# A change to a kernel

A Trainium2 kernel in raw Bass. Each change is traced through the code before it is run; then its result is given, and at the end why.

## The inputs

From the reference program:

~~~python
D_MODEL = 1024
BATCH = 1
SEQ = 512
DEPTH = 2
CHUNK = 64
N_MIXERS = 2
GLA_HEADS = 4
GLA_DK = D_MODEL // 2
GLA_DV = D_MODEL
GLA_DK_HEAD = GLA_DK // GLA_HEADS
GLA_DV_HEAD = GLA_DV // GLA_HEADS
GLA_GATE_RANK = 16
GLA_GATE_TAU = 16.0
GLA_IN_WIDTH = 2 * GLA_DK + 2 * GLA_DV + GLA_GATE_RANK
ATT_HEADS = 16
ATT_HEAD_DIM = D_MODEL // ATT_HEADS
LEFT_CHUNKS = 8
BAND = (LEFT_CHUNKS + 1) * CHUNK
MAX_REL = 128
N_REL = 2 * MAX_REL + 1
D_FF = 4 * D_MODEL
DEEPNORM_ALPHA = (2.0 * DEPTH) ** 0.25
DEEPNORM_BETA = (8.0 * DEPTH) ** -0.25
LN_EPS = 1e-5
RMS_EPS = 1e-6
NEG_INF = -1e30
N_GLA_LAYERS = (DEPTH + 1) // 2
N_ATT_LAYERS = DEPTH // 2
HGRN_HEADS = 4
HGRN_KEY = 128
HGRN_VAL = 128
HGRN_KW = HGRN_HEADS * HGRN_KEY
HGRN_VW = HGRN_HEADS * HGRN_VAL
HGRN_CHUNK = 64
POOL_WINDOWS = (2, 4, 8, 16)
POOL_GROUP = 128
POOL_WIDTH = POOL_GROUP * len(POOL_WINDOWS)
FOX_HEADS = 16
FOX_HEAD_DIM = 64
FOX_WIDTH = FOX_HEADS * FOX_HEAD_DIM
FOX_BLOCK = 128
N_ODD = DEPTH // 2
def setup_inputs(seed=0):
    out = dict(first_inputs(seed))
    for name, value in second_inputs(seed + 1).items():
        if name != "x":
            out[name + "_2"] = value
    return out
def setup_inputs(seed=0):
    import zlib
    import numpy as np
    out = dict(_drawn_inputs(seed))
    spreads = {}
    factors = {'gla_b_gk': 6.422,
     'gla_g_norm': 8.0,
     'att_b_in': 7.44,
     'att_rel_bias': 7.17,
     'norm_g_2': 2.943,
     'ada_b_2': 2.992,
     'hgrn_lb_2': 7.488,
     'hgrn_onorm_g_2': 7.82,
     'pool_scale_2': 8.0,
     'fox_qnorm_g_2': 8.0,
     'fox_knorm_g_2': 8.0}
    for name, (base, spread) in spreads.items():
        noise = np.random.default_rng([zlib.crc32(name.encode()), seed]).standard_normal(out[name].shape)
        drawn = base * np.exp(spread * noise) if base else spread * noise
        out[name] = __import__('jax').numpy.asarray(drawn.astype(out[name].dtype))
    for name, factor in factors.items():
        out[name] = (out[name] * factor).astype(out[name].dtype)
    return out
~~~

## The kernel

This version passes the check below. Parts that the changes do not touch are left out, as marked.

~~~python
from contextlib import ExitStack
import concourse.bass as bass
from concourse import mybir
F32 = mybir.dt.float32
F32R = mybir.dt.float32r
U32 = mybir.dt.uint32
ALU = mybir.AluOpType
ACT = mybir.ActivationFunctionType
AX = mybir.AxisListType.X
P = 128
SEQ = 512
D = 1024
ST = SEQ // P
KT = D // P
COLS = 512
HK = 4
# ... lines 17 to 40 left out
def build(nc, T, out):
# ... lines 42 to 46 left out
    with ctx:
        banks = ctx.enter_context(nc.psum_tensor("bank", [P, 8, COLS], F32))
        bank = [banks[:, i, :] for i in range(8)]
# ... lines 50 to 60 left out
        ident = sb("ident", [P, P])
        ones = sb("ones", [P, P])
# ... lines 63 to 68 left out
        ctmp = sb("ctmp", [P, 16])
        modcol = sb("modcol", [P, 48])
        scol = sb("scol", [P, KT])
        bcol = sb("bcol", [P, KT])
# ... lines 73 to 87 left out
        def col(name, k=0, n=1):
            return cols[:, ROWS[name] + k:ROWS[name] + k + n]
# ... lines 90 to 135 left out
        def sp_half(sp, j, slot, src, peel=False):
            if not peel:
                sp.wait_ge(lo_made, j - 1)
            sp.dma_start(raw[:, slot], src).then_inc(raw_ld[slot], 16)
# ... lines 140 to 155 left out
        def act_high(act, q, slot, peel=False):
# ... lines 157 to 159 left out
            act.activation(wsp[:, slot, 0], raw[:, slot], ACT.Copy).then_inc(hi_made, 1)
# ... lines 161 to 171 left out
        def first_half(pe, j, kind, free, free_at, ts, before={}):
# ... lines 173 to 183 left out
        def pe_tile(pe, out_ap, slot, k, kk, t, kind, start, stop, low_x=None):
            for n, (a, b) in enumerate([(0, 0), (0, 1), (1, 0)]):
# ... lines 186 to 194 left out
        def pe_panel(pe, j, bk, kind, free, free_at, ts, first, last, between=None):
            if first:
                first_half(pe, j, kind, free, free_at, ts, {(3, 2): between} if between else {})
            for t, h in LAST_FIRST if last else [(t, h) for h in range(1 if first else 0, 2) for t in range(ST)]:
# ... lines 199 to 208 left out
                elif h == 1:
# ... lines 210 to 238 left out
        def pe_first_x(pe, g):
            pe.wait_ge(x_ld, 16 * g + 16)
            for k in (2 * g, 2 * g + 1):
                if k >= 2:
                    pe.wait_ge(TS["in_gla_in"]["bank_free"], k - 1)
                for t in range(ST):
                    mm = pe.transpose(bank[X_BANK + k % 2][:, t * P:t * P + P], x[:, t, k * P:k * P + P], ident[:, :])
# ... lines 246 to 252 stand in the diff
                pe.wait_ge(s["tok_ready"], 1 + k // HK)
                if k == 0:
                    pe.wait_ge(mod_made, 4)
                elif k in (2, 3):
                    pe.wait_ge(g_sem["g"], ST + k + 1)
                for t in range(ST):
                    mm = pe.transpose(bank[k][:, t * P:t * P + P], gg[:, t, k * P:k * P + P], ident[:, :])
                mm.then_inc(s["tr_done"], 1)
        def pe_transposes_hgrn(pe, ks):
            s = TS["mid_even_out"]
            for k in ks:
                if k in (0, 3, KT - 1):
                    pe.wait_ge(s["tok_ready"], {0: 1, 3: 2, KT - 1: 3}[k])
                elif k == 2:
                    pe.wait_ge(h_sem["pc"], 4)
                at = k * P - 3 * P if 3 <= k < KT - 1 else COLS + min(k, 3) * P
                for t in range(ST):
                    mm = pe.transpose(bank[k][:, t * P:t * P + P], tok[:, t, at:at + P], ident[:, :])
                mm.then_inc(s["tr_done"], 1)
        def pe_transposes_by_tile(pe, ts, need, ahead, between=None):
            s = TS[ts]
            def turn(k, t):
                return pe.transpose(bank[k][:, t * P:t * P + P], tok[:, t, k * P:k * P + P], ident[:, :])
# ... lines 276 to 290 left out
        def act_transposed(act, ts, scale, bias, at_half=None):
            s = TS[ts]
            for k in range(KT):
                if k == HK and at_half:
                    at_half()
# ... lines 296 to 303 stand in the diff
                    act.wait_ge(s["xT_ready"], s["k0"] + k - 1)
                kw = {}
                if scale is not None:
                    kw["scale"] = scale(k)
                if bias is not None:
                    kw["bias"] = bias(k)
                act.activation(u32[:, k % 2], src[:, :], ACT.Identity, **kw).then_inc(s["u_made"], 1)
                act.activation(xT[:, 0, k], src[:, :], ACT.Identity, **kw).then_inc(s["bank_free"], 1)
# ... lines 312 to 323 left out
        def dchain(dve, ins):
            ins.then_inc(dve_step, 1)
            dcount[0] += 1
            dve.wait_ge(dve_step, dcount[0])
        def achain(act, ins):
            ins.then_inc(act_step, 1)
            acount[0] += 1
            act.wait_ge(act_step, acount[0])
        def sp_ff(sp, l, ada, rows):
# ... lines 333 to 358 left out
            for r, row in enumerate(rows):
# ... lines 360 to 458 left out
        def act_ff(act, l):
# ... lines 460 to 469 left out
            def high(m, h):
                for t in range(4):
                    act.wait_ge(s["sq_done"], 4 * m + t + 1)
                    act.activation(h[:, 0, t], h32[l][:, t], ACT.Copy).then_inc(s["hhi_done"], 1)
# ... lines 474 to 497 left out
        def dve_ff(dve, l, cb, layers, gate, ln_at, before_pair, affine):
# ... lines 499 to 514 left out
            def add(i, n, peel=False):
                c = slice(n * COLS, n * COLS + COLS)
                for t in range(ST):
# ... lines 518 to 524 left out
                    else:
                        dve.wait_ge(s["acc_done"], 8 * i - 8 + 4 * n + t + 1)
                        ins = dve.tensor_tensor(y, bank[4 + t][:, :], y, ALU.add)
# ... lines 528 to 575 left out
            dve.sem_inc(x_new, 1)
# ... lines 577 to 590 left out
        def dve_mod_tile(dve, acc, w, k, c, ld, ld_at, used, done):
# ... lines 592 to 594 left out
            else:
                dve.wait_ge(used, done)
                ins = dve.scalar_tensor_tensor(acc, w, c, acc, ALU.mult, ALU.add)
            ins.then_inc(used, 1)
        def pe_modcols(pe, acc, blocks, bk, done, wrap=6 * KT, at=0):
            for b in blocks:
                a = b % wrap * P
                mm = pe.matmul(bank[bk][:, at + b:at + b + 1], acc[:, a:a + P], ones[:, 0:1], start=True, stop=True)
            if done:
                mm.then_inc(done, 1)
# ... lines 605 to 649 left out
        def act_rms(act, name, t):
# ... lines 651 to 653 left out
            for c in halves_of_last(t):
                act.activation(tok[:, t, c], x[:, t, c], ACT.Copy, scale=rms[:, t:t + 1]).then_inc(TS["in_" + name]["tok_ready"], 1)
# ... lines 656 to 658 left out
        def dve_w16_split(dve, pad, done):
            dchain(dve, dve.memset(pad[:, :, :, :].bitcast(F32), 0.0))
            dchain(dve, dve.tensor_copy(pad[:, 0, :, 0:GLA_R], w16[:, :, :]))
            dve.sem_inc(done, 1)
            dve.tensor_tensor(pad[:, 1, :, 0:GLA_R], w16[:, :, :], pad[:, 0, :, 0:GLA_R].bitcast(F32), ALU.subtract)\
               .then_inc(done, 1)
        def dve_residual(dve, l, tiles):
            for t in tiles:
                dchain(dve, dve.tensor_tensor(x[:, t], tok[:, t], lnrow[l][:, 0], ALU.mult))
                ins = dve.tensor_tensor(x[:, t], x[:, t], lnrow[l][:, 1], ALU.add)
                dchain(dve, ins)
            if t == ST - 1:
                dve.sem_inc(x_new, 1)
# ... lines 672 to 675 left out
        X_BANK, SUM_BANK = 4, 6
# ... lines 677 to 687 left out
        acc0 = tok[:, :, :].rearrange("p s d -> p (s d)")
        gcum = sb("gcum", [P, 2, SEQ], where=g_ctx)
        gAT = sb("gAT", [P, 2, ST, P], where=g_ctx)
# ... lines 691 to 788 left out
        cumd = nc.dram_tensor("cumd", (HEADS, SEQ), F32, kind="Internal").ap()
        x_ld, w16_ld, gk2_ld, gate_ld, ln_ld = (sem(n) for n in ("x_ld", "w16_ld", "gk2_ld", "gate_ld", "ln_ld"))
        vtr_done, cols_made, esil_done = (sem(n) for n in ("vtr_done", "cols_made", "esil_done"))
        ada0_ld = [sem(f"ada0_ld{i}") for i in range(RING)]
        ada0_used = sem("ada0_used")
        mod_done, mod_made, lohi_made, gkT_done = sem("mod_done"), sem("mod_made"), sem("lohi_made"), sem("gkT_done")
# ... lines 795 to 816 left out
        def gla_pe(pe):
            s = g_sem
            free = TS["in_gla_in"]["bank_free"]
            def piece(i):
                seq, (t, h) = 2 + i // 8, PIECE[i % 8]
                if h == 0:
# ... lines 823 to 825 left out
                    elif before // 4 % 2 == 0:
# ... lines 827 to 830 left out
                    if t == 0:
                        low_ready(pe, base["gla_in"] + 2 * seq + h, k)
                    mm = pe_tile(pe, bank[GLA_D + t % 2][:, :], h, k, HK * h + k, t, "N", h == 0 and k == 0, h == 1 and k == HK - 1)
                if t == 3:
                    mm.then_inc(w_used, 1)
# ... lines 836 to 842 stand in the diff
                        mm = pe.matmul(bank[GLA_S][0:2 * GLA_R, :], lohi[:, k].rearrange("p b r -> p (b r)"), xT[:, a, k, :],
                                       start=(k == 0 and a == 0), stop=(k == KT - 1 and a == 1))
                mm.then_inc(gkT_done, 1)
            def gate_logits(h):
                if h == 0:
# ... lines 848 to 851 left out
            def turned(h):
# ... lines 853 to 855 left out
                for c in range(ST):
                    mm = pe.transpose(bank[GLA_S][:, c * P:c * P + P], gke[:, h % 2, c * P:c * P + P], ident[:, :])
                mm.then_inc(s["keT"], 1)
            def scores(h):
                pe.wait_ge(s["qk"], 4 * h + 4)
                pe.wait_ge(s["keTs"], h + 1)
                for b, kk, qq in ((0, gkf[:, h % 2], gq[:, h]), (1, gkb[:, h % 2], gqb[:, h % 2])):
                    for c in range(ST):
                        cc = slice(c * P, c * P + P)
                        mm = pe.matmul(bank[GLA_S + b][:, cc], kk[:, cc], qq[:, cc], start=True, stop=True)
                mm.then_inc(s["a"], 1)
            def chunk_states(h, part):
# ... lines 868 to 875 left out
                for n in range(4 * part, min(4 * part + 4, NC - 1)):
                    pp = slice((n % 2) * CH, (n % 2) * CH + CH)
# ... lines 878 to 880 left out
            def output(h):
# ... lines 882 to 885 left out
                for c in range(ST):
                    mm = pe.matmul(gla_o(h, c), gAT[:, h % 2, c, :], gv[:, c, h * GLA_DV:h * GLA_DV + GLA_DV], start=True, stop=False,
                                   skip_group_check=True)
                    for n in (2 * c, 2 * c + 1):
                        if n == 0:
                            continue
                        r = slice((n % 2) * CH, (n % 2) * CH + CH)
                        mm = pe.matmul(gla_o(h, c)[r, :], gq[:, h, n * CH:n * CH + CH], gst[:, n, :], start=False,
                                       stop=True, skip_group_check=True)
                mm.then_inc(s["o"], 1)
            ts = TS["in_gla_in"]
# ... lines 897 to 910 left out
            for h in range(2):
                for t in range(ST):
                    pe_piece(pe, "gla_in", "in_gla_in", 1, 4, "T", h, t, free, ST)
# ... lines 914 to 916 left out
            for i in range(4 * 8):
# ... lines 918 to 921 left out
                for h, at in enumerate((2, 4, 13, 17)):
                    if i == at:
                        turned(h)
                for h, at in enumerate((3, 5, 15, 20)):
# ... lines 926 to 933 left out
                if i == 22:
                    pe.wait_ge(ada0_used, 6 * KT)
                    pe.wait_ge(s["at"], GLA_H)
                    pe_modrow(pe, acc0, 2 * D, GLA_S, mod_done)
                if i == 23:
                    pe.wait_ge(ada0_used, 10 * KT)
                    pe.wait_ge(mod_made, 2)
                for b in COLUMNS_AT.get(i, ()):
                    mm = pe.matmul(bank[GLA_S][:, b:b + 1], acc0[:, b % (ST * KT) * P:b % (ST * KT) * P + P], ones[:, 0:1], start=True, stop=True)
                    if b == 39:
                        mm.then_inc(mod_done, 1)
                if i == 30:
                    pe.wait_ge(ada0_used, N0)
                    pe.wait_ge(mod_made, 3)
                    pe_modrow(pe, acc0, D, GLA_S, mod_done)
        def gla_act(act):
            s = g_sem
            free = TS["in_gla_in"]["bank_free"]
            def query_key(seq, t):
# ... lines 953 to 955 left out
                act.activation((gq, gk)[seq][:, t], bank[4 * seq + t][:, :], ACT.Copy).then_inc(free, 1)
            def evac(i):
# ... lines 958 to 961 left out
                ps, c = bank[GLA_D + t % 2][:, :], slice((seq - 2) // 2 * COLS, (seq - 2) // 2 * COLS + COLS)
                if seq in (2, 4):
                    act.activation(gv[:, t, c], ps, ACT.Copy).then_inc(free, 1)
                    return
                achain(act, act.activation(gg[:, t, c], ps, ACT.Exp, scale=-1.0))
                achain(act, act.activation(gg[:, t, c], gg[:, t, c], ACT.Ln, bias=1.0))
                act.activation(gg[:, t, c], gg[:, t, c], ACT.Exp, scale=-1.0).then_inc(s["sg"], 1)
            def softplus(h):
# ... lines 970 to 973 left out
                achain(act, act.activation(t, gla_pre(h), ACT.Abs, bias=col("gla_b_gk", h)))
                achain(act, act.activation(t, t, ACT.Exp, scale=-1.0))
# ... lines 976 to 984 left out
            def keys(h):
                act.wait_ge(s["keT"], h + 1)
                act.activation(gke[:, h % 2], bank[GLA_S][:, :], ACT.Copy).then_inc(s["keTs"], 1)
            def squares(h):
                act.wait_ge(s["o"], h + 1)
                for c in range(ST):
                    achain(act, act.activation(gjunk, gla_o(h, c), ACT.Square, accum_out=gss[:, h, c:c + 1]))
# ... lines 992 to 996 left out
            act.activation(gkT[0:2 * GLA_R, :], bank[GLA_S][0:2 * GLA_R, :], ACT.Copy).then_inc(s["gkT"], 1)
# ... lines 998 to 1005 left out
            for i in range(4 * 8):
                for h, at in enumerate((None, None, 4, 6)):
                    if i == at:
                        softplus(h)
                for h, at in enumerate((None, None, 11, 15)):
                    if i == at:
                        exps(h)
                for h, at in enumerate((2, 4, 13, 17)):
                    if i == at:
                        keys(h)
                for h, at in enumerate((12, 19, 28, 31)):
# ... lines 1017 to 1019 left out
                if i % 8 in (5, 7):
                    act_high(act, base["gla_in"] // 2 + 3 + i // 8, i % 8 // 6)
        MODS_AT = (1, 2, 1, 1, 1, 1, 0, 0, 2, 2, 2, 1, 0, 1, 0, 0, 1, 3, 3, 2, 2, 2, 2, 1, 2, 4, 3, 2, 2, 0, 0, 0)
        def gla_dve(dve, modulation):
            s = g_sem
# ... lines 1025 to 1031 stand in the diff
                if h >= 2:
                    dve.wait_ge(s["exps"], 3 * h - 3)
                dchain(dve, dve.tensor_scalar(c, gla_pre(h), col("gla_b_gk", h), 0.0, ALU.add, ALU.min))
                dve.tensor_tensor(c, c, gkf[:, h % 2], ALU.subtract).then_inc(s["la"], 1)
                dve.wait_ge(s["la"], h + 1)
# ... lines 1037 to 1058 left out
            def taken(h):
# ... lines 1060 to 1062 left out
                for r in range(2):
                    pp = slice(r * CH, r * CH + CH)
                    fw = bank[GLA_S][pp, :].rearrange("p (c t) -> p c t", c=ST)[:, :, pp]
                    dchain(dve, dve.tensor_copy(gAT[pp, h % 2, :, pp], fw))
                for r in range(2):
                    pp = slice(r * CH, r * CH + CH)
                    bw = bank[GLA_S + 1][pp, :].rearrange("p (c t) -> p c t", c=ST)[:, :, pp]
                    m = gmask[pp, pp].bitcast(U32).unsqueeze(1).broadcast_to([CH, ST, CH])
                    dchain(dve, dve.copy_predicated(gAT[pp, h % 2, :, pp], m, bw))
                dve.sem_inc(s["at"], 1)
            def states(h, part):
# ... lines 1074 to 1082 left out
                dve.sem_inc(s["state"], 1)
            def gate(n):
                t, c = n % ST, slice(n // ST * COLS, n // ST * COLS + COLS)
                dve.wait_ge(s["sg"], n + 1)
                dve.tensor_tensor(gg[:, t, c], gg[:, t, c], bank[GLA_D + t % 2][:, :], ALU.mult).then_inc(s["g"], 1)
            def written(h, tiles):
                dve.wait_ge(s["ss"], h + 1)
                hv_ = slice(h * GLA_DV, h * GLA_DV + GLA_DV)
# ... lines 1091 to 1094 left out
            def row(r, gate_row):
                if r == 0:
                    dve.wait_ge(gate_ld, 32)
                dve.wait_ge(mod_done, 2 + 2 * r)
                dve_modrow(dve, gate_row, GLA_S)
                dve.sem_inc(mod_made, 1)
# ... lines 1101 to 1105 left out
            for i in range(4 * 8):
                if i == 29:
                    dve.wait_ge(mod_done, 3)
                    dve.tensor_tensor(modcol[:, 24:40], bank[GLA_S][:, 24:40], col("b_ada", 24, 16), ALU.add).then_inc(mod_made, 1)
                for g, at in enumerate((11, 12, None, None, 27, 28, 31)):
                    if i == at:
                        gate(g)
                for h, at in enumerate((3, 5, 15, 20)):
# ... lines 1114 to 1117 left out
                for h, at in enumerate((8, 12, 24, 28)):
                    if i in (at, at + 1):
                        states(h, i - at)
                for h, at in enumerate((16, 19)):
                    if i == at:
                        written(h, range(ST))
                for h, at in enumerate((None, None, 4, 6)):
                    if i == at:
                        gates(h)
                for h, at in enumerate((None, None, 10, 14)):
# ... lines 1128 to 1131 left out
                for h, at in enumerate((0, 2, 11, 15)):
# ... lines 1133 to 1141 left out
            dve.sem_inc(TS["mid_gla_out"]["tok_ready"], 1)
            written(2, range(3))
            gate(7)
            written(2, range(3, 4))
            written(3, range(ST))
            dve.wait_ge(s["out"], 4 * GLA_H)
# ... lines 1148 to 1154 stand in the diff
        both = {n: sem("att_" + n) for n in ("s", "mx", "ex", "nm", "tr", "pt", "pv", "hi", "ol", "split")}
        bt_ld = [sem("bt_ld0"), sem("bt_ld1")]
        ct_ld = [sem("ct_ld0"), sem("ct_ld1")]
        a_sem = {"u0": 0, **both}
        f_sem = {n: sem("fox_" + n) for n in ("normed", "sq", "ms", "ln", "rs", "fl", "z", "sp", "la", "cum", "lohi", "bf", "oh", "cw")}
        f_sem.update(both, u0=NU)
        def in_slots(halves):
            out, u, n, done = {}, 0, 0, 0
            for half, tiles in enumerate(halves):
                for i, (kind, at, cuts) in enumerate(tiles):
# ... lines 1165 to 1172 left out
        def turned_tiles(p, *cuts):
            return [("T", (p, i), c) for i, c in enumerate(cuts)]
# ... lines 1175 to 1187 left out
        def pe_slot_piece(pe, name, ts, piece, first_free):
# ... lines 1189 to 1191 left out
            for k in range(k0, k1):
                if i == 0 and k % 2 == 0:
                    low_ready(pe, base[name] + 2 * PHASE0[name] + half, k // 2)
                for n, (a, b) in enumerate(PASSES):
# ... lines 1196 to 1203 left out
        V_BANK = (2, 3, 0, 1)
        def pe_piece(pe, name, ts, seq, bk, kind, h, t, free, free_at, order=range(ST)):
# ... lines 1206 to 1216 left out
            elif h == 1:
                mm.then_inc(tile_done, 1)
        def pe_out_piece(pe, s, name, n, t, h):
            j = base[name] + 2 * n
            for k in range(HK):
# ... lines 1222 to 1226 left out
                for q, (a, b) in enumerate(PASSES):
# ... lines 1228 to 1231 left out
            elif h == 1:
# ... lines 1233 to 1241 left out
        def dve_split(dve, hi, lo, src, done):
            dchain(dve, dve.tensor_copy(hi, src))
            dve.tensor_tensor(lo, src, hi.bitcast(F32), ALU.subtract).then_inc(done, 1)
        def dve_split_of(dve, s, ring, src, p):
            if p >= 2:
                dve.wait_ge(s["s"], s["u0"] + ST * (p - 1))
            dve_split(dve, ring[:, p % 2, 0], ring[:, p % 2, 1], src[:, p], s["split"])
        def pe_pairs(pe, s, name, out_name, ts, work, qr, kr, v, pr, pt, mask, o_read, columns={}):
            u0 = s["u0"]
# ... lines 1251 to 1257 stand in the diff
                if u >= 3:
                    pe.wait_ge(s["pt"], u0 + u - 2)
                for i, (a, b) in enumerate(PASSES):
                    for j in range(2):
                        r = slice(j * HD, j * HD + HD)
                        mm = pe.matmul(bank[x_bank(u) + j][:, 0:n], qr[r, p % 2, a, qt * P:qt * P + P], kr[r, p % 2, b, 0:n],
                                       start=(i == 0), stop=(i == 2 and not mask), skip_group_check=True)
                if mask:
                    for i in range(2):
                        for j in range(2):
                            r = slice(j * HD, j * HD + HD)
                            mm = pe.matmul(bank[x_bank(u) + j][:, n - P:n], mask[0][r, i, :], mask[1][r, i, :], start=False, stop=(i == 1),
                                           skip_group_check=True)
# ... lines 1271 to 1275 left out
            for u in range(NU + 2):
# ... lines 1277 to 1280 left out
                if u in columns:
                    pe.wait_ge(TS[ts]["bank_free"], KT + ST * PHASE0[name] + 4 * ST)
                    pe_modcols(pe, modacc[0], columns[u], D_BANK, mod_done if columns[u][-1] == 39 else None)
                if 1 <= u <= NU:
                    w = u - 1
                    pe.wait_ge(s["nm"], 2 * (u0 + w + 1))
                    for j in range(2):
                        for kt in range(UNITS[w][1] + 1):
                            c = slice(kt * P, kt * P + P)
                            mm = pe.transpose(bank[x_bank(w) + j][:, c], pr[:, w % 3, j, c], ident[:, :])
                    mm.then_inc(s["tr"], 1)
                if u in work and u + 1 < NU:
                    scores(u + 1)
                if u >= 2:
# ... lines 1295 to 1301 stand in the diff
                    for kt in range(qt + 1):
                        for j in range(2):
                            mm = pe.matmul(bank[O_BANK][j * HD:j * HD + HD, qt * P:qt * P + P],
                                           v[:, kt, (2 * p + j) * HD:(2 * p + j) * HD + HD], pt[:, w % 2, j, kt * P:kt * P + P],
                                           start=(kt == 0), stop=(kt == qt), skip_group_check=True)
# ... lines 1307 to 1309 left out
        def v_free(name, p, qt):
            before = 4 if p < 6 else {"att_in": 12, "odd_in": 10}[name]
            return KT + ST * PHASE0[name] + before + qt + 1
        def act_pairs(act, s, name, ts, work, pr, pt, mx, sm, evac, load, out_high, high_at):
            u0 = s["u0"]
            for u in range(NU + 4):
                if u >= 6 and u % ST == high_at:
                    out_high(u // ST - 1)
                if u < NU:
                    n = UNITS[u][1] * P + P
# ... lines 1320 to 1324 left out
                    if u % ST == ST - 1 and u // ST + 2 < PAIRS:
# ... lines 1326 to 1332 left out
                if 1 <= u <= NU:
                    w = u - 1
                    n = UNITS[w][1] * P + P
# ... lines 1336 to 1338 left out
                    act.activation(pt[:, w % 2, :, 0:n], banks[:, x_bank(w):x_bank(w) + 2, 0:n], ACT.Copy).then_inc(s["pt"], 1)
        def dve_pairs(dve, s, bias, pr, mx, sm, rec, split_q, split_k, ready, extra):
            u0 = s["u0"]
            ready(0)
            for u in range(NU + 4):
                if u < NU:
                    p, qt = UNITS[u]
                    n = qt * P + P
# ... lines 1347 to 1352 left out
                if 1 <= u <= NU:
                    w = u - 1
                    n = UNITS[w][1] * P + P
# ... lines 1356 to 1361 left out
                if u < NU and u // ST + 1 < PAIRS:
# ... lines 1363 to 1365 left out
                    elif u % ST == 1:
                        split_k(p)
                    elif u % ST == 3:
# ... lines 1369 to 1379 left out
        def att_act(act):
# ... lines 1381 to 1387 left out
            for seq in range(3):
# ... lines 1389 to 1391 left out
                for t in range(ST):
# ... lines 1393 to 1399 left out
                    else:
                        act.activation(tok[:, t, 0:COLS], bank[4 + V_BANK[t]][:, :], ACT.Copy).then_inc(free, 1)
            act_ahead(act, "att_in", 2, 1)
            def evac(half, kind, at):
# ... lines 1404 to 1406 left out
                else:
                    c = COLS if half == 2 else COLS + COLS // 2
                    act.activation(tok[:, at, c:c + COLS // 2], bank[D_BANK][:, 0:COLS // 2], ACT.Copy).then_inc(free, 1)
# ... lines 1410 to 1468 left out
        def fox_act(act):
            s = f_sem
            free = TS["in_odd_in"]["bank_free"]
            def copied(seq, t):
                wait_tile(act, "odd_in", seq, t)
                src = bank[seq % 2 * 4 + t][:, :]
                dst = tok[:, t, 0:COLS] if seq == 4 else fox_tile(ST * seq + t)
                if seq == 4:
                    src = bank[V_BANK[t]][:, :]
                act.activation(dst, src, ACT.Copy).then_inc(free, 1)
# ... lines 1479 to 1527 left out
            def evac(half, kind, at):
                if kind == "N":
                    c = COLS if half == 2 else COLS + COLS // 2
                    act.activation(tok[:, at, c:c + COLS // 2], bank[D_BANK][:, 0:COLS // 2], ACT.Copy).then_inc(free, 1)
                else:
                    p = sum(at)
                    if p >= ST:
                        act.wait_ge(s["ol"], PAIRS + p - ST + 1)
                    act.activation(gT[:, p % ST], bank[D_BANK][:, :], ACT.Tanh, scale=0.5).then_inc(s["z"], 1)
            def out_high(p):
                act.wait_ge(s["oh"], p + 1)
                act.activation(o_hi["odd_out"][:, p], gT[:, p % ST], ACT.Copy).then_inc(s["hi"], 1)
            act_pairs(act, s, "odd_in", "in_odd_in", ODD_IN, fP, fPT, f_max, f_sum, evac, fox_bias_load, out_high, 3)
        def fox_dve(dve):
# ... lines 1542 to 1580 left out
            def extra(u):
# ... lines 1582 to 1592 left out
                if u >= 7 and u % ST == 3:
                    p = u // ST - 1
                    dve.wait_ge(s["hi"], PAIRS + p + 1)
# ... lines 1596 to 1598 left out
        def fox_bias_load(eng, p):
            src = bass.AP(cumd.tensor, 2 * p * SEQ, [[0, P], [SEQ, 2], [1, SEQ]])
            eng.dma_start(ct[:, p % 2], src).then_inc(ct_ld[p % 2], 16)
# ... lines 1602 to 1622 left out
        def hgrn_pe(pe):
# ... lines 1624 to 1677 left out
            def output(h):
# ... lines 1679 to 1682 left out
                for c in range(ST):
                    pe.matmul(bank[HO_BANK][:, c * P:c * P + P], hAT[:, h, c, :], hv[:, c, h * P:h * P + P], start=(c == 0), stop=False,
                              skip_group_check=True)
# ... lines 1686 to 1726 left out
        def hgrn_act(act):
            s = h_sem
            free = TS["in_even_in"]["bank_free"]
            def evac(i):
# ... lines 1731 to 1735 left out
                if seq in (2, 4):
                    act.activation((hv if seq == 2 else hu)[:, t], ps, ACT.Copy).then_inc(free, 1)
# ... lines 1738 to 1751 left out
            def keys(h):
# ... lines 1753 to 1755 left out
                act.activation(hkeT[:, h % 2], bank[KE_BANK][:, :], ACT.Copy).then_inc(s["keTs"], 1)
# ... lines 1757 to 1762 left out
            def pool_copy(g):
                act.wait_ge(s["po"], g + 1)
                act.activation(tok[:, :, g * P:g * P + P], bank[KE_BANK][:, :].rearrange("p (t c) -> p t c", t=ST),
                               ACT.Copy).then_inc(s["pc"], 1)
# ... lines 1767 to 1793 left out
        def hgrn_dve_bounds(dve):
# ... lines 1795 to 1800 left out
            dve.sem_inc(s["lb"], 1)
# ... lines 1802 to 1807 left out
        def hgrn_dve(dve):
# ... lines 1809 to 1860 left out
            def states(h):
# ... lines 1862 to 1869 left out
                dve.sem_inc(s["state"], 1)
# ... lines 1871 to 1883 left out
            def pool(g):
# ... lines 1885 to 1888 left out
                dchain(dve, dve.tensor_tensor_scan(pool_sum, ones[:, 0:1].broadcast_to([P, SEQ]), u, 0.0, ALU.mult, ALU.add))
# ... lines 1890 to 1922 left out
            dve.sem_inc(ready, 1)
# ... lines 1924 to 1930 left out
            dve.sem_inc(ready, 1)
            def last_head():
                written(3)
                dve.wait_ge(s["out"], 16)
                dve.sem_inc(ready, 1)
# ... lines 1936 to 1940 left out
        def _(sp):
            sp.dma_start(vrow[:, :, :], T["vec_rows"].rearrange("(t p) n -> p t n", p=P)).then_inc(vec_ld, 16)
            def x_columns(g):
                if g:
                    sp.wait_ge(x_ld, 16 * g)
                c = slice(g * GROUP, g * GROUP + GROUP)
                sp.dma_start(x[:, :, c], T["x"][0].rearrange("(s p) d -> p s d", p=P)[:, :, c]).then_inc(x_ld, 16)
            def first_weights(part):
                sp_half(sp, part, part, W["gla_in"][:, HK * part:HK * part + HK, 0:COLS], peel=True)
            def first_tiles(g, pairs):
                for i in pairs:
                    if g >= 2:
                        sp.wait_ge(ada0_used, KT * (g - 2) + 2 * i + 2)
# ... lines 1954 to 1969 stand in the diff
            for r, (gate, piece) in enumerate([(gate1, 2), (gate2, 5)]):
                sp.dma_start(gate[:, :], T["b_ada"][0, piece * D:piece * D + D].partition_broadcast(P)).then_inc(gate_ld, 16)
            w = W["gla_in"]
            def ada0_tile(g):
                sp.wait_ge(ada0_used, 4 * KT + g - RING + 1)
# ... lines 1975 to 1989 left out
            sp_ff(sp, 0, ADA[1].unsqueeze(2), [T["b_ada"][1, i * D:i * D + D] for i in (2, 5)])
# ... lines 1991 to 1996 left out
            sp.wait_ge(a_sem["ol"], PAIRS)
# ... lines 1998 to 2009 left out
            for seq, panel in enumerate((0, 2, 1, 3, 4)):
# ... lines 2011 to 2014 left out
            for half, panel in enumerate((6, 6.5, 5, 7, 5.5, 7.5)):
                sp_column_half(sp, "odd_in", half, int(panel * COLS))
            sp_panels(sp, "odd_out", 2)
            for n in range(2):
                for t in range(ST):
                    sp.wait_ge(out_ready, ST * n + t + 1)
                    c = slice(n * COLS, n * COLS + COLS)
# ... lines 2022 to 2024 left out
        def _(pool):
            def made(ins):
                ins.then_inc(const_made, 1)
            for buf, v in [(ones, 1.0), (ident, 0.0)]:
                made(pool.memset(buf[:, :], v))
            pool.wait_ge(const_made, 2)
            made(pool.affine_select(out=ident[:, :], in_=ident[:, :], compare_op=ALU.not_equal, fill=1.0, base=0,
# ... lines 2032 to 2042 left out
            for n, r in enumerate((slice(0, HD), slice(HD, P))):
                pool.wait_ge(const_made, 9 + max(POOLS) + n)
                made(pool.memset(bones[r, r].bitcast(F32), 1.0))
            halves = [lmask[:, i, :].rearrange("p (n two h) -> p n two h", two=2, h=h)[:, :, 1, :] for i, h in enumerate(LEVELS)]
# ... lines 2047 to 2050 left out
            for i, (h, v) in enumerate(zip(LEVELS, halves)):
# ... lines 2052 to 2055 left out
            for i, (h, v) in enumerate(zip(LEVELS, halves)):
                made(pool.affine_select(out=v, in_=v, compare_op=ALU.is_ge, fill=0.0, base=h - 1,
                                        pattern=[[2 * h, P // (2 * h)], [0, h]], channel_multiplier=-1))
            def low(i, slot):
                pool.wait_ge(hi_made, 2 * i + slot + 1)
                for k in range(HK):
                    ins = pool.tensor_tensor(wsp[:, slot, 1, k], raw[:, slot, k], wsp[:, slot, 0, k].bitcast(F32), ALU.subtract)
# ... lines 2063 to 2067 left out
        scale_at = lambda k: scol[:, k:k + 1]
        bias_at = lambda k: bcol[:, k:k + 1]
        @block.scalar
        def _(act):
            act.preload_act_table_set(LN_EXP)
            act.wait_ge(vtr_done, 1)
            act.activation(cols[:, :], bank[0][:, 0:NV * P], ACT.Copy).then_inc(cols_made, 1)
            act.wait_ge(cols_made, 1)
            act.activation(ctmp[:, :], col("c", 0, 16), ACT.Exp, scale=-1.0).then_inc(esil_done, 1)
# ... lines 2077 to 2083 stand in the diff
            act_normalised_tiles(act, "gla_out", TS["hid_ff0"]["tok_ready"], base["gla_out"] // 2 + 2)
            act_transposed(act, "hid_ff0", scale_at, bias_at, lambda: act_high(act, base["ff0"] // 2, 1))
            act_ff(act, 0)
            act_normalised_tiles(act, "ff0", TS["in_att_in"]["tok_ready"], base["att_in"] // 2)
            act_transposed(act, "in_att_in", scale_at, bias_at, lambda: act_high(act, base["att_in"] // 2, 1))
# ... lines 2089 to 2091 left out
            act_transposed(act, "hid_ff1", scale_at, bias_at, lambda: act_high(act, base["ff1"] // 2, 1))
# ... lines 2093 to 2098 left out
            act_transposed(act, "in_even_in", scale_at, bias_at, lambda: act_high(act, base["even_in"] // 2, 1))
# ... lines 2100 to 2102 left out
            def fn(b, t, ps):
                return act.activation((hq, hf)[b][:, t], ps[:, :], (ACT.Copy, ACT.Sigmoid)[b])
# ... lines 2105 to 2113 left out
            act_transposed(act, "in_odd_in", scale_at, bias_at, lambda: act_high(act, base["odd_in"] // 2, 1))
# ... lines 2115 to 2117 left out
        def _(pe):
            pe.wait_ge(vec_ld, 16)
            pe.wait_ge(const_made, 3)
            for t in range(NV):
                mm = pe.transpose(bank[0][:, t * P:t * P + P], vrow[:, t, :], ident[:, :])
            mm.then_inc(vtr_done, 1)
# ... lines 2124 to 2146 left out
        def _(dve):
            dve.wait_ge(esil_done, 1)
            dchain(dve, dve.tensor_scalar(ctmp[:, :], ctmp[:, :], 1.0, None, ALU.add))
            dchain(dve, dve.reciprocal(ctmp[:, :], ctmp[:, :]))
            dchain(dve, dve.tensor_tensor(csil[:, :], ctmp[:, :], col("c", 0, 16), ALU.mult))
            def first_tile(g, k):
# ... lines 2153 to 2179 stand in the diff
            dve.wait_ge(w16_ld, 16)
            dchain(dve, dve.tensor_copy(lohi[:, :, 0, :], w16[:, :, :]))
            dve.sem_inc(lohi_made, 1)
            dve.tensor_tensor(lohi[:, :, 1, :], w16[:, :, :], lohi[:, :, 0, :].bitcast(F32), ALU.subtract).then_inc(lohi_made, 1)
            def modulation(tiles):
                for g in tiles:
                    at = (2 * D + g // KT * COLS) % (ST * D)
                    dve_mod_tile(dve, acc0[:, at:at + COLS], ring0[:, g % RING], g % KT, csil[:, g % KT:g % KT + 1], ada0_ld[g % RING],
                                 16 * (4 + g // RING + 1), ada0_used, 4 * KT + g)
# ... lines 2189 to 2195 left out
            def next_columns(at, bk, bias, done, off=0):
                c = slice(at, at + 16)
                dve.wait_ge(mod_done, done)
                dchain(dve, dve.tensor_tensor(modcol[:, c], bank[bk][:, off + at:off + at + 16], bias, ALU.add))
            def next_rows(l, one, done):
                dve.wait_ge(brow_ld, 32 * l + 32)
                for r, gate in enumerate((gate1, gate2)):
                    dve.wait_ge(mod_done, done + r)
                    for n in range(2):
                        c = slice(n * COLS, n * COLS + COLS)
                        dchain(dve, dve.scalar_tensor_tensor(gate[:, c], bank[4 + 2 * r + n][:, :], one, brow[l][:, r, c], ALU.add, ALU.add))
                dve.sem_inc(mod_made, 1)
            def rms_fold(l):
                dchain(dve, dve.tensor_scalar(ctmp[:, 0:8], modcol[:, 24 * l + 8:24 * l + 16], 1.0, None, ALU.add))
                dchain(dve, dve.tensor_tensor(scol[:, :], col("norm_g_2", KT * l, KT), ctmp[:, 0:8], ALU.mult))
                dchain(dve, dve.tensor_copy(bcol[:, :], modcol[:, 24 * l:24 * l + 8]))
            ready = TS["hid_ff0"]["tok_ready"]
            dve_fold(dve, 0, 0, 24, 32)
            dve.sem_inc(ready, 1)
# ... lines 2215 to 2217 left out
            dchain(dve, dve.tensor_scalar(bq8[:, :], col("att_b_in", 0, KT), HD ** -0.5, None, ALU.mult))
            ready = TS["in_att_in"]["tok_ready"]
            def before_pair0():
                next_columns(0, ST, col("b_ada", 48, 16), 5)
                dve_fold(dve, 0, 1, 0, 8)
                dve.sem_inc(mod_made, 1)
# ... lines 2224 to 2230 left out
            next_columns(24, D_BANK, col("b_ada", 72, 16), 8)
            dve_fold(dve, 1, 0, 24, 32)
            dve.sem_inc(mod_made, 1)
# ... lines 2234 to 2236 left out
            def before_pair1():
                next_columns(0, ST, col("ada_b_2", 0, 16), 9)
                rms_fold(0)
                dve.sem_inc(mod_made, 1)
# ... lines 2241 to 2247 left out
            next_columns(24, HK - 1, col("ada_b_2", 24, 16), 12, SEQ - P)
            next_rows(1, 0.0, 10)
            dve.sem_inc(x_new, 1)
# ... lines 2251 to 2253 left out
            def gated(name, gate, new, halves):
                for n in range(2):
                    for t in range(ST):
                        c = slice(n * COLS, n * COLS + COLS)
                        wait_tile(dve, name, n, t)
                        dchain(dve, dve.tensor_tensor(tok[:, t, c], bank[4 * n + t][:, :], gate[:, c], ALU.mult))
                        ins = dve.tensor_tensor(x[:, t, c], x[:, t, c], tok[:, t, c], ALU.add)
# ... lines 2261 to 2263 left out
            dve.sem_inc(x_new, 1)
# ... lines 2265 to 2303 left out
~~~

## The check

Each version is built for the chip and then run in the instruction-level simulator with its race detector on. The run must end, and the outputs must be finite and agree with the reference within bounds. A version can fail by a data race, a semaphore race, a deadlock, NaN or inf, wrong values, a read of memory that it has not written, or a refusal by the build. The simulator fills memory that was never written with NaN and refuses most reads of bytes that still belong to an earlier tile.

## Change 1, to the kernel above

~~~diff
--- before.py
+++ after.py
@@ -246,7 +246,12 @@
                 mm.then_inc(TS["in_gla_in"]["tr_done"], 1)
         def pe_first_columns(pe, g):
             pe.wait_ge(ada0_used, KT * (g + 1))
-            pe_modcols(pe, acc0, [2 * g, 2 * g + 1, KT + 2 * g, KT + 2 * g + 1], KT - 1, vtr_done if g < HK - 1 else mod_done)
+            sums = bank[KT - 1]
+            pe.matmul(sums[:, 4 * g:4 * g + 4], ident[:, :], modcol[:, 4 * g:4 * g + 4], start=True, stop=False, skip_group_check=True)
+            for n, b in enumerate((2 * g, 2 * g + 1, KT + 2 * g, KT + 2 * g + 1)):
+                mm = pe.matmul(sums[:, 4 * g + n:4 * g + n + 1], acc0[:, b * P:b * P + P], ones[:, 0:1], start=False, stop=True,
+                               skip_group_check=True)
+            mm.then_inc(vtr_done if g < HK - 1 else mod_done, 1)
         def pe_transposes_gla(pe):
             s = TS["mid_gla_out"]
             for k in range(KT):
@@ -296,8 +301,10 @@
                 act.wait_ge(s["tr_done"], s["k0"] + k + 1)
                 src = bank[k]
                 if ts == "in_gla_in":
-                    src = bank[X_BANK + k % 2]
-                    act.wait_ge(lohi_made, k // 2 + 1)
+                    src, c = bank[X_BANK + k % 2], slice(2 * k, 2 * k + 4)
+                    if k % 2 == 0:
+                        act.wait_ge(*((vtr_done, k // 2 + 2) if k < KT - 2 else (mod_done, 1)))
+                        achain(act, act.activation(ctmp[:, c], bank[KT - 1][:, c], ACT.Copy))
                 elif ts == "hid_ff1" and k == 0:
                     act.wait_ge(mod_made, 7)
                 if k >= 2:
@@ -836,7 +843,7 @@
                 elif h == 1:
                     mm.then_inc(tile_done, 1)
             def low_rank():
-                pe.wait_ge(lohi_made, 6)
+                pe.wait_ge(lohi_made, 2)
                 pe.wait_ge(free, KT + 1)
                 for k in range(KT):
                     for a in range(2):
@@ -1025,7 +1032,6 @@
             dve.wait_ge(const_made, NCONST)
             dchain(dve, dve.memset(greset, 1.0))
             dchain(dve, dve.memset(greset[:, 0::CH], 0.0))
-            dchain(dve, dve.memset(gAT[:, :, :, :], 0.0))
             def gates(h):
                 c = gcum[:, h % 2]
                 dve.wait_ge(s["softplus"], h + 1)
@@ -1148,7 +1154,7 @@
             dve.sem_inc(TS["mid_gla_out"]["tok_ready"], 1)
         PAIRS = HEADS // 2
         NU = ST * PAIRS
-        UNITS = [(p, qt) for p in range(PAIRS) for qt in range(ST)]
+        UNITS = [(p, qt if p < PAIRS - 1 else ST - 1 - qt) for p in range(PAIRS) for qt in range(ST)]
         D_BANK, O_BANK = 6, 7
         x_bank = lambda u: 2 * ((u + 1) % 3)
         PASSES = ((0, 0), (0, 1), (1, 0))
@@ -1251,7 +1257,7 @@
             def scores(u):
                 p, qt = UNITS[u]
                 n = qt * P + P
-                if qt == 0:
+                if u % ST == 0:
                     pe.wait_ge(s["split"], u0 // 2 + 2 * p + 2)
                 if u == 1:
                     pe.wait_ge(TS[ts]["bank_free"], KT + ST * PHASE0[name])
@@ -1295,7 +1301,7 @@
                     w = u - 2
                     p, qt = UNITS[w]
                     pe.wait_ge(s["pt"], u0 + w + 1)
-                    if qt == 0 and p:
+                    if w % ST == 0 and p:
                         pe.wait_ge(*o_read(p - 1))
                     if p >= PAIRS // 2:
                         pe.wait_ge(TS[ts]["bank_free"], v_free(name, p, qt))
@@ -1954,16 +1960,11 @@
                     for k in (2 * i, 2 * i + 1):
                         sp.dma_start(ring_s[:, g % 2, k], by_two(ADA[0][:, k, 0:2 * D])[:, :, g * GROUP:g * GROUP + GROUP])\
                           .then_inc((ada0_ld, ff_ada_ld)[g % 2][i], 16)
-            first_tiles(0, range(2))
-            x_columns(0)
-            first_weights(0)
-            first_tiles(0, range(2, HK))
-            first_tiles(1, range(HK))
-            x_columns(1)
-            first_weights(1)
-            for g in range(2, HK):
+            for g in range(HK):
                 first_tiles(g, range(HK))
                 x_columns(g)
+                if g < 2:
+                    first_weights(g)
             sp.dma_start(w16[:, :, :], W["gla_in"][:, :, 6 * COLS:6 * COLS + GLA_R]).then_inc(w16_ld, 16)
             for b in range(2):
                 sp.dma_start(wgk2[b * GLA_R:b * GLA_R + GLA_R, :], T["gla_w_gk2"][0]).then_inc(gk2_ld, 16)
@@ -2077,7 +2078,8 @@
             act_high(act, 0, 0, peel=True)
             def second_weights():
                 act_high(act, 0, 1, peel=True)
-            act_transposed(act, "in_gla_in", scale_at, bias_at, second_weights)
+            act_transposed(act, "in_gla_in", lambda k: ctmp[:, k // 2 * 4 + 2 + k % 2:k // 2 * 4 + 3 + k % 2],
+                           lambda k: ctmp[:, k // 2 * 4 + k % 2:k // 2 * 4 + k % 2 + 1], second_weights)
             gla_act(act)
             act_transposed(act, "mid_gla_out", lambda k: col("gla_g_norm", k), None)
             act_out(act, "gla_out")
@@ -2153,27 +2155,25 @@
                 acc = by_two(acc0[:, 0:2 * D])[:, :, g * GROUP:g * GROUP + GROUP]
                 sums, w, c = by_two(bank[SUM_BANK][:, :]), ring_s[:, g % 2, k], csil[:, k:k + 1]
                 dve.wait_ge((ada0_ld, ff_ada_ld)[g % 2][k // 2], 32 * (g // 2) + 32)
+                if g or k:
+                    dve.wait_ge(ada0_used, KT * g + k)
                 if k == 0:
                     ins = dve.tensor_scalar(sums, w, c, None, ALU.mult)
                 else:
-                    dve.wait_ge(ada0_used, KT * g + k)
                     ins = dve.scalar_tensor_tensor(sums if k < KT - 1 else acc, w, c, sums, ALU.mult, ALU.add)
                 ins.then_inc(ada0_used, 1)
-            def first_sums(g):
-                dve.wait_ge(*((vtr_done, g + 2) if g < HK - 1 else (mod_done, 1)))
-                sums, c = bank[KT - 1], 2 * g
-                dchain(dve, dve.tensor_tensor(bcol[:, c:c + 2], sums[:, c:c + 2], col("b_ada", c, 2), ALU.add))
-                dchain(dve, dve.tensor_tensor(ctmp[:, 0:2], sums[:, KT + c:KT + c + 2], col("b_ada", KT + c, 2), ALU.add))
-                dchain(dve, dve.tensor_tensor(scol[:, c:c + 2], ctmp[:, 0:2], ones[:, c:c + 2], ALU.add))
-                dve.sem_inc(lohi_made, 1)
+            by_pair = lambda a: a.rearrange("p (g k) -> p g k", k=2)
+            first_bias = modcol[:, 0:16].rearrange("p (g k) -> p g k", k=4)
+            dchain(dve, dve.tensor_copy(first_bias[:, :, 0:2], by_pair(col("b_ada", 0, KT))))
+            dchain(dve, dve.tensor_scalar(first_bias[:, :, 2:4], by_pair(col("b_ada", KT, KT)), 1.0, None, ALU.add))
+            dchain(dve, dve.memset(gAT[:, :, :, :], 0.0))
             for g in range(HK):
                 for k in range(KT):
                     first_tile(g, k)
-                    if g and k == 2:
+                    if g and k == 3:
                         dve_split_x(dve, "in_gla_in", 2 * g - 2)
-                    elif g and k == 4:
+                    elif g and k == 5:
                         dve_split_x(dve, "in_gla_in", 2 * g - 1)
-                first_sums(g)
             dve.sem_inc(mod_made, 1)
             for k in range(KT - 2, KT):
                 dve_split_x(dve, "in_gla_in", k)
~~~

### Trace

1. The hunks, in order.
 - `pe_first_columns`: bank 7, columns 4g to 4g+3, now seeded by `ident` times `modcol`; signals `vtr_done` or `mod_done`.
 - `act_transposed`: ACT copies bank 7 columns 2k to 2k+3 into `ctmp` on even k; the `lohi_made` wait goes.
 - `low_rank`: the `lohi_made` threshold goes from 6 to 2.
 - `gla_dve`: the `gAT` memset leaves, to reappear before the first tiles.
 - `UNITS`: the last pair runs qt 3, 2, 1, 0; the two `qt == 0` tests become `u % ST == 0` and `w % ST == 0`.
 - SP: tiles, x columns and weights are issued in plain order of g.
 - ACT call: scale and bias come from `ctmp`.
 - DVE: `first_tile` also waits at k=0, `first_sums` is gone, `modcol[:, 0:16]` is filled, and the splits move to k 3 and 5.

2. Index check. `first_bias` is [P,4,4]. Places 0:2 of group g take `b_ada` columns 2g, 2g+1, and places 2:4 take columns KT+2g, KT+2g+1 plus 1.0. PE enumerates b = 2g, 2g+1, KT+2g, KT+2g+1 onto 4g to 4g+3, the same order. For g=0 ACT copies 0:4; for g=1 (k=2) 4:8; for g=3 (k=6) 12:16. The scale at k=3 is column 4+2+1=7 and the bias is 5; at k=7 they are 15 and 13. These are the old `scol` and `bcol` values.

3. Does the seed accumulate correctly? The PSUM page of the Trainium skill says a first matmul clears the written bits of the whole bank over its quadrants but not the data, then sets bits where it writes. The seed sets four columns; each following `start=False` matmul writes one of those four, so it adds. Group g=1 clearing group 0's bits harms nothing, since group 0 is finished and never added to again. `ident` and `modcol` are SBUF fp32 operands and all 128 partitions are written.

4. Who writes `modcol[:, 0:16]` before the seed reads it? DVE does, through two `dchain` calls before `first_tile(0, 0)`. PE waits `ada0_used` 8 for g=0, increments that follow on DVE. `cols` is ready because DVE first waits `esil_done`, which ACT raises after `cols_made`.

5. Counts on ACT: `vtr_done` is 1 after the row transposes, then 2, 3, 4 for g=0..2; `mod_done` is 1 for g=3. ACT waits 2 at k=0, 3 at k=2, 4 at k=4, and `mod_done` 1 at k=6. Both semaphores are raised by PE in issue order. `achain` completes the copy before the activations read `ctmp` as scale and bias. Overwriting `ctmp` follows the DVE read for `csil`, which `dchain` finished before the tiles that PE waited for.

6. Can PE write bank 7 for g+1 while ACT reads it for g? The old DVE reader ordered this by its own program; ACT does not directly. `pe_first_columns(1)` waits `ada0_used` 16. DVE reaches 16 only past `dve_split_x(…, 0)`, after `first_tile(1, 3)`. That split consumes the `u32` ACT makes at k=0, after the bank 7 copy finished under `achain`. The split's body is left out, but its input exists only after `u_made`. The same holds for g=2 (split 2, ACT k=2) and g=3 (split 4, ACT k=4). The collision is closed.

7. Later writers of bank 7: the panel on banks 4 to 7 must already follow ACT's reads of `X_BANK` at k=6 and 7, through `free`. ACT's last bank 7 copy is at k=6, before the `bank_free` increment of k=6. Its place is earlier than reads that were already guarded.

8. The removed `first_sums` held a wait that kept `first_tile(g+1, 0)` from overwriting `SUM_BANK` before `first_tile(g, 7)` finished reading. The new `if g or k:` waits `ada0_used` 8, 16, 24 at k=0, exactly that completion. `mod_made` 1 can now fire while tile (3, 7) is still running; the printed thresholds are 2 and up, and the following `dve_split_x` of 6 needs ACT k=6, hence `mod_done` 1. So modulation tiles wrapping onto `acc0` still come after PE's column reads.

9. `lohi_made` loses four increments. The remaining ones are the `sem_inc` after a `dchain` copy and the completion of the subtraction, total 2. `low_rank` waiting 2 needs both.

10. Is there a cycle in the start-up? SP sends tiles 0, x 0, weights 0, tiles 1, x 1 (waits `x_ld` 16), weights 1. Tiles 2 need `ada0_used` 2 to 8, which need no x. Tiles 3 need 10 to 16; DVE passes split 0 and 1 there, needing x 0 and columns 0 (`ada0_used` 8). Group 2 needs splits 2 and 3, thus x 1 and columns 1 (`ada0_used` 16). ACT at k=2 also needs the split of 0, done in group 1. At k=4 ACT takes weights 1, already issued. Nothing waits on its own successor.

11. `gAT` is zeroed earlier, under `dchain`, and `taken` later writes only the diagonal blocks. Its allocation call is named separately in `g_ctx`; how `ring_s` is placed is left out. No printed line writes `gAT` between the memset and `taken`.

12. `UNITS`: units 28 to 31 are (7,3), (7,2), (7,1), (7,0). `scores(28)` now carries the split wait, with 2*7+2 = 16. PV at w=28 carries `o_read(6)`, before its first overwrite of `O_BANK`. With the old tests those would have landed on unit 31; both were changed. `v_free` for (7,3) is before+4, which (6,3) already required one unit earlier, so no later evacuation is demanded. Widths come from `UNITS[w][1]` on PE, ACT and DVE: scores, transposes and `pt` all use n=512 for w=28 and n=128 for w=31.

13. Does the reversed order disturb `O_BANK`? Each qt owns its 128 columns; its kt=0 matmul clears bits only, and each group closes before the next qt. Bias loads and splits are keyed on u // ST and stop before pair 7. The `pv` signalling line is left out; nothing printed ties it to a particular qt.

14. Weighing: the riskiest new access is ACT's read of bank 7 beside PE's next group, closed by the DVE split between tiles 3 and 7 of each group. The left-out `pv` and `ring_s` lines leave some doubt, but no printed line yields a fault. The forecast is a pass.

Verdict before the run: it passes the check (chance of passing: 80 in 100).

### Result

The version passed the check. It also gave the right result on a Trainium2 chip.

## Why change 1 passed

A near version failed with a data race:

~~~text
RaceCondition: Single-core race (core 0)
WRITE(bank) without proper synchronization with prior op READ(bank) which is DVE instruction #14, but this WRITE is only synchronized with DVE instructions through #13.
[cut]
~~~

From that version to this one:

~~~diff
--- before.py
+++ after.py
@@ -2156,8 +2156,9 @@
                 sums, w, c = by_two(bank[SUM_BANK][:, :]), ring_s[:, g % 2, k], csil[:, k:k + 1]
                 dve.wait_ge((ada0_ld, ff_ada_ld)[g % 2][k // 2], 32 * (g // 2) + 32)
+                if g or k:
+                    dve.wait_ge(ada0_used, KT * g + k)
                 if k == 0:
                     ins = dve.tensor_scalar(sums, w, c, None, ALU.mult)
                 else:
-                    dve.wait_ge(ada0_used, KT * g + k)
                     ins = dve.scalar_tensor_tensor(sums if k < KT - 1 else acc, w, c, sums, ALU.mult, ALU.add)
                 ins.then_inc(ada0_used, 1)
~~~

The place that could most easily have broken is `bank[SUM_BANK]` between groups. `first_tile(g, 7)` reads `sums` there, and `first_tile(g + 1, 0)` overwrites it. In the kernel before the change `first_sums(g)` stood between the two: its wait on `vtr_done` (or `mod_done`) followed PE's `pe.wait_ge(ada0_used, KT * (g + 1))`, so tile 7 had completed. The change deletes that block. What holds now is `if g or k:` with `dve.wait_ge(ada0_used, KT * g + k)`, which at k=0 waits for 8, 16 and 24.

The near version kept this wait in the `else`, so no tile with k=0 waited on `ada0_used`. Its message names a WRITE of `bank` after a READ by DVE instruction #14, with synchronization only through #13. Three `csil` instructions, three for `first_bias` and `gAT`, then eight tiles make `first_tile(0, 7)` the fourteenth. Its own wait for 7 covers the thirteenth. The racing write is thus likely `first_tile(1, 0)`, though the message does not name it.

The deciding rule comes from the message: the checker asks for proper synchronization (a completion wait or an explicit drain) between a DVE read and a later DVE overwrite of the same bytes. The Trainium skill's page "VectorE: DVE Perf Modes" says that a same-engine read after write is not safe without a semaphore, but its measurement does not cover a write after a read. The near version on a chip: not run.

The trace in hindsight. Step 8 decided it: it found that the deleted `first_sums` carried the order for `SUM_BANK`, and that the k=0 wait for 8, 16, 24 replaces it. Step 14 ranks another access as riskiest, ACT's read of bank 7, and has one false phrase: "between tiles 3 and 7 of each group". `if g and k == 3` gives no split in group 0, so this holds for groups 1 to 3, as step 6 had it; the closure stands, since only groups 1 to 3 follow an ACT read. Step 6 rests on the left-out body of `dve_split_x`, step 7 on the left-out order of the panel, steps 11 and 13 on left-out `ring_s` and `pv` lines. The pass settles those doubts for this version.

To carry over. When a change deletes a block between two uses of one PSUM buffer on VectorE, list the waits in that block and check that a completion wait or an explicit drain still stands before the first overwrite of each group, k=0 included.
